# A change to a kernel

A Trainium2 kernel in Tile. Each change is traced through the code before it is run; then its result is given, and at the end why.

## The inputs

From the reference program:

~~~python
D_MODEL = 1024
BATCH = 1
SEQ = 512
DEPTH = 1
N_HEADS = 8
HEAD_DIM = 64
ATTN_WIDTH = N_HEADS * HEAD_DIM
MOBA_BLOCK = 256
MOBA_TOPK = 3
Q_BLOCK = 128
POOL_WINDOWS = (2, 4, 8, 16)
N_POOL_GROUPS = 4
POOL_WIDTH = D_MODEL // 2
POOL_GROUP = POOL_WIDTH // N_POOL_GROUPS
N_BUCKETS = 32
MAX_DISTANCE = 128
D_FF = 2816
CONV_WIDTH = 3
N_BRANCHES = 2
ALPHA = (2.0 * DEPTH) ** 0.25
BETA = (8.0 * DEPTH) ** -0.25
LN_EPS = 1e-5
IN_COLS = 3 * ATTN_WIDTH + POOL_WIDTH + N_BRANCHES * D_MODEL
NEG = -1e30
kernel_name = "hybrid_moba_pool_gated_deepnorm"
_drawn_inputs = setup_inputs
def setup_inputs(seed: int = 0) -> dict:
    key = jax.random.key(seed)
    ks = jax.random.split(key, 20)
    f32 = jnp.float32
    nrm = lambda k, shape, s: jax.random.normal(k, shape, f32) * s
    x = jax.random.normal(ks[0], (BATCH, SEQ, D_MODEL), f32)
    w_in = nrm(ks[1], (DEPTH, D_MODEL, IN_COLS), D_MODEL ** -0.5)
    col_scale = jnp.ones((IN_COLS,), f32).at[2 * ATTN_WIDTH:3 * ATTN_WIDTH].set(BETA)
    w_in = w_in * col_scale
    rel_bias = nrm(ks[2], (N_HEADS, N_BUCKETS), 0.5)
    w_pool_group = nrm(ks[3], (DEPTH, N_POOL_GROUPS, POOL_GROUP, POOL_GROUP), POOL_GROUP ** -0.5)
    pool_scale = 1.0 + nrm(ks[4], (DEPTH, POOL_WIDTH), 0.02)
    w_branch_attn = nrm(ks[5], (DEPTH, ATTN_WIDTH, D_MODEL), ATTN_WIDTH ** -0.5 * BETA)
    w_branch_pool = nrm(ks[6], (DEPTH, POOL_WIDTH, D_MODEL), POOL_WIDTH ** -0.5 * BETA)
    w_out = nrm(ks[7], (DEPTH, D_MODEL, D_MODEL), D_MODEL ** -0.5 * BETA)
    ln1_g = 1.0 + nrm(ks[8], (DEPTH, D_MODEL), 0.02)
    ln1_b = nrm(ks[9], (DEPTH, D_MODEL), 0.02)
    w_ffn_in = nrm(ks[10], (DEPTH, D_MODEL, 2 * D_FF), D_MODEL ** -0.5)
    conv_w = nrm(ks[11], (DEPTH, CONV_WIDTH, D_FF), CONV_WIDTH ** -0.5)
    conv_b = nrm(ks[12], (DEPTH, D_FF), 0.01)
    w_ffn_out = nrm(ks[13], (DEPTH, D_FF, D_MODEL), D_FF ** -0.5 * BETA)
    ln2_g = 1.0 + nrm(ks[14], (DEPTH, D_MODEL), 0.02)
    ln2_b = nrm(ks[15], (DEPTH, D_MODEL), 0.02)
    return {"x": x, "w_in": w_in, "rel_bias": rel_bias, "w_pool_group": w_pool_group,
            "pool_scale": pool_scale, "w_branch_attn": w_branch_attn, "w_branch_pool": w_branch_pool,
            "w_out": w_out, "ln1_g": ln1_g, "ln1_b": ln1_b, "w_ffn_in": w_ffn_in,
            "conv_w": conv_w, "conv_b": conv_b, "w_ffn_out": w_ffn_out,
            "ln2_g": ln2_g, "ln2_b": ln2_b}
def setup_inputs(seed=0):
    import zlib
    import numpy as np
    out = dict(_drawn_inputs(seed))
    spreads = {}
    factors = {'rel_bias': 8.0,
     'pool_scale': 25.232,
     'w_branch_attn': 3.195,
     'ln1_g': 2.857,
     'ln1_b': 2.706,
     'conv_b': 22.808,
     'ln2_g': 8.253,
     'ln2_b': 8.231}
    for name, (base, spread) in spreads.items():
        noise = np.random.default_rng([zlib.crc32(name.encode()), seed]).standard_normal(out[name].shape)
        drawn = base * np.exp(spread * noise) if base else spread * noise
        out[name] = __import__('jax').numpy.asarray(drawn.astype(out[name].dtype))
    for name, factor in factors.items():
        out[name] = (out[name] * factor).astype(out[name].dtype)
    return out
~~~

## The kernel

This version passes the check below.

~~~python
import math
from contextlib import ExitStack
import concourse.bass as bass
import concourse.tile as tile
from concourse import mybir
from concourse._compat import with_exitstack
F32 = mybir.dt.float32
F32R = mybir.dt.float32r
AF = mybir.ActivationFunctionType
ALU = mybir.AluOpType
PSUM = bass.MemoryType.PSUM
P = 128
S = 512
D = 1024
KT = D // P
NT = S // P
H = 8
DH = 64
DFF = 2816
NF = DFF // P
POOL_WINDOWS = (2, 4, 8, 16)
N_BUCKETS = 32
MAX_DISTANCE = 128
ALPHA = 2.0 ** 0.25
EPS = 1e-5
NEG = -1e30
STRIP = 640
PAD = 16
LEAD = 3
RING = 5
TMP = 4
PLAIN = (3, 2)
WARM = 7
KH = NF // 2
TAIL = 8
GSEVEN = 4
SEVEN = tuple(range(4, 18))
AHEAD = {"A": 4, "X": 5, "D": 6}
PRODUCTS = ("T3", "B11", "B21", "T1", "T2", "B22", "T4")
@with_exitstack
def layer_kernel(ctx: ExitStack, tc: tile.TileContext, xT, x, w_v, w_c, rel_bias, invcnt, w_group,
                 pscale, w_br, w_out, lnr, w_fi, convp, w_fo, out):
    nc = tc.nc
    const = ctx.enter_context(tc.tile_pool(name="const", bufs=1))
    wp = ctx.enter_context(tc.tile_pool(name="wp", bufs=1))
    edge = ctx.enter_context(tc.tile_pool(name="edge", bufs=1, side="right"))
    edge.tile([P, 8], F32, name="edge_t")
    actp = ExitStack()
    act = actp.enter_context(tc.tile_pool(name="act", bufs=1, side="right"))
    ps = ctx.enter_context(tc.tile_pool(name="ps", bufs=8, space=PSUM))
    dram = ctx.enter_context(tc.tile_pool(name="dram", bufs=1, space=bass.MemoryType.DRAM))
    def bank(name):
        return ps.tile([P, S], F32, tag="ps", name=name)
    def flip(v):
        (pst, pn), (_, n) = v.ap
        return bass.AP(tensor=v.tensor, offset=v.offset + P - 1, ap=[[pst, pn], [P, n // P], [-1, P]])
    def split(hi, lo, src, copy=None):
        if copy:
            copy(hi, src)
        else:
            nc.scalar.activation(hi, src, AF.Copy)
        state["lo"] = nc.vector.tensor_tensor(lo, src, hi.bitcast(F32), op=ALU.subtract)
        return state["lo"]
    pairs = S // P
    first = {"q": 0, "k": 4, "p": 8, "g": 12}
    chunks = [w_v[c] for c in range(4)]
    at = {}
    pair_of = {}
    def add(key, *tiles):
        at[key] = len(chunks)
        chunks.extend(tiles)
    def add_seven(key, *two):
        pair_of[key] = two
        for q in "AXDY":
            add((*key, q), (key, q))
    for j in PLAIN:
        add(("p", j), w_c[first["p"] + j])
    add_seven(("i", 0), w_c[first["p"]], w_c[first["p"] + 1])
    for p in range(pairs):
        add_seven(("i", 1 + p), w_c[first["q"] + p], w_c[first["k"] + p])
    fill = [("g", 8 * g + f) for f in range(GSEVEN) for g in range(2)]
    for n, j in fill:
        add((n, j), w_c[first[n] + j])
    for f in range(KT - 1):
        add(("br", f), w_br[f])
    for f in range(GSEVEN, KT):
        add_seven(("g", f), w_c[first["g"] + f], w_c[first["g"] + KT + f])
    add(("br", KT - 1), w_br[KT - 1])
    WO0 = len(chunks)
    chunks += [w_out[k * P:(k + 1) * P, :] for k in range(KT)]
    FI0 = len(chunks)
    for f in range(NF):
        if f in SEVEN:
            add_seven(("f", f), w_fi[2 * f], w_fi[2 * f + 1])
        else:
            add(("f", f, "a"), w_fi[2 * f])
            add(("f", f, "u"), w_fi[2 * f + 1])
    FO0 = len(chunks)
    chunks += [(p, c) for p in PRODUCTS for c in range((KH + 1) // 2)]
    ready = {}
    state = {"next": 0, "limit": WO0 - 1}
    def fetch(pool=None, early=None):
        i = state["next"]
        state["next"] = i + 1
        for q, ahead in AHEAD.items():
            while coming[q]:
                key = coming[q][0]
                n, f = key
                if not homes.get((n, q)) or at[n, f, q] > i + (ahead if q != "A" or (n, f - 1) in pair_of else 0):
                    break
                fetch_raw(coming[q].pop(0), q)
        if isinstance(chunks[i], tuple):
            ready[i] = (fetch_fo if i >= FO0 else fetch_seven)(i, *chunks[i])
            return
        raw = wp.tile([P, D], F32, tag="wraw", name=f"wraw{i}", bufs=3)
        if pool is None:
            hi = wp.tile([P, D], F32R, tag="whi", name=f"whi{i}", bufs=RING)
            lo = wp.tile([P, D], F32R, tag="wlo", name=f"wlo{i}", bufs=RING)
        else:
            hi = pool.tile([P, D], F32R, name=f"whi{i}")
            lo = pool.tile([P, D], F32R, name=f"wlo{i}")
        parts = 2 if early else 1
        for c in range(parts):
            sl = slice(c * (D // parts), (c + 1) * (D // parts))
            (nc.scalar if early else nc.sync).dma_start(raw[:, sl], chunks[i][:, sl])
            split(hi[:, sl], lo[:, sl], raw[:, sl], fast if early and c == 0 else None)
            if c == 0 and early:
                early()
        ready[i] = (hi, lo)
    raws = {}
    pending = []
    coming = {q: list(pair_of) for q in "DAX"}
    def araw(f):
        return wp.tile([P, D], F32, tag="wraw", name=f"araw{f}", bufs=3)
    homes = {(n, "A"): araw for n in "igf"}
    def fetch_raw(key, q):
        a, u = pair_of[key]
        r = raws[key, q] = homes[key[0], q](key[1])
        if q == "A":
            nc.sync.dma_start(r, a)
        elif q == "D":
            nc.sync.dma_start(r, u[:, S:])
        else:
            v = r.rearrange("p (a c) -> p a c", a=2)
            (pst, pn), (est, _) = u.ap
            nc.sync.dma_start(v, bass.AP(tensor=u.tensor, offset=u.offset, ap=[[pst, pn], [0, 2], [est, S]]))
            state["acc"] = nc.gpsimd.dma_start(
                v, bass.AP(tensor=a.tensor, offset=a.offset, ap=[[pst, pn], [u.offset + S - a.offset, 2], [est, S]]),
                accum_op=ALU.add)
    def fetch_seven(i, key, q):
        n = S if q == "D" else D
        raw = raws[key, "A" if q == "Y" else q]
        if q == "Y":
            for c, o in ((slice(0, S), raws[key, "X"][:, S:]), (slice(S, D), raw[:, :S])):
                nc.vector.tensor_tensor(raw[:, c], o, raw[:, c], op=ALU.add)
        hi = wp.tile([P, D], F32R, tag="whi", name=f"whi{i}", bufs=RING)[:, :n]
        lo = wp.tile([P, D], F32R, tag="wlo", name=f"wlo{i}", bufs=RING)[:, :n]
        split(hi, lo, raw)
        return hi, lo
    def half(name, sl):
        return w_fo[int(name[1]) - 1, 2 - int(name[2])][:, sl]
    def piece(c):
        return slice(c * D, min((c + 1) * D, KH * S))
    def fetch_fo(i, name, c):
        sl = piece(c)
        n = sl.stop - sl.start
        step = {"T3": "=B11", "B11": "+B12", "T1": "+B22", "T2": "+B21", "T4": None}
        if name in step:
            raw = tw[:, sl]
        else:
            raw = wp.tile([P, D], F32, tag="wraw", name=f"wraw{i}", bufs=3)[:, :n]
            nc.sync.dma_start(raw, half(name, sl))
        hi = wp.tile([P, D], F32R, tag="whi", name=f"whi{i}", bufs=RING)[:, :n]
        lo = wp.tile([P, D], F32R, tag="wlo", name=f"wlo{i}", bufs=RING)[:, :n]
        split(hi, lo, raw)
        then = step.get(name)
        if then and then[0] == "+":
            nc.gpsimd.dma_start(raw, half(then[1:], sl), accum_op=ALU.add)
        elif then:
            nc.sync.dma_start(raw, half(then[1:], sl))
        return hi, lo
    def weights(i):
        while state["next"] <= min(i + LEAD, state["limit"]):
            fetch()
        return ready[i]
    def mm3(out_, w, a, start, stop, pin=False, **kw):
        (wh, wl), (ah, al) = w, a
        ins = nc.tensor.matmul(out_, wh, ah, start=start, stop=False, **kw)
        if pin:
            tc.keep_in_program_order(ins)
        nc.tensor.matmul(out_, wh, al, start=False, stop=False, **kw)
        nc.tensor.matmul(out_, wl, ah, start=False, stop=stop, **kw)
    def split3(v, a):
        return tuple(t.rearrange("p (a c) -> p a c", a=a) for t in v)
    t1, t2 = slice(0, 256), slice(256, 512)
    k1, k2 = slice(0, 4), slice(4, 8)
    parts = ("nT1", "T3", "nT2", "T4")
    def flush():
        if pending:
            pending.pop()()
    def t_form(n, tt, b11, b12, b21, b22):
        if n in ("nT1", "T3"):
            v, a = {"nT1": (b11, b11), "T3": (b12, b22)}[n]
            nc.vector.tensor_tensor(v, a, b12, op=ALU.subtract)
        else:
            v, a = {"nT2": (b22, b11), "T4": (b21, b22)}[n]
            nc.vector.scalar_tensor_tensor(v, a, -1.0, v, op0=ALU.mult, op1=ALU.subtract)
        split(*tt[n], v)
    def s_mm(key, q, part, act_, b, start, pin=False):
        wh, wl = split3(weights(at[(*key, q)]), 4 if q == "D" else KT)
        for k in range(4):
            mm3(b, (wh[:, 4 * part + k, :], wl[:, 4 * part + k, :]), (act_[0][:, k, :], act_[1][:, k, :]),
                start and k == 0, k == 3, pin and k == 0, skip_group_check=not start)
    def seven(key, whole, tt, y, u, done, between=None):
        ba, bb, bc = (bank(f"s{q}{key[0]}{key[1]}") for q in "abc")
        chain, low, c11 = ba[:, 256:], bb[:, :256], bc[:, :256]
        def b_(k, t):
            return whole[0][:, k, t], whole[1][:, k, t]
        s_mm(key, "A", 0, b_(k1, t1), chain, True)
        nc.scalar.activation(y, chain, AF.Copy)
        s_mm(key, "A", 1, b_(k2, t1), c11, True)
        flush()
        s_mm(key, "X", 0, tt["T3"], low, True)
        nc.scalar.activation(u[:, t2], low, AF.Copy)
        s_mm(key, "Y", 0, tt["nT2"], chain, False)
        nc.scalar.activation(u[:, t1], chain, AF.Copy)
        s_mm(key, "D", 0, tt["T4"], low, False)
        nc.vector.tensor_tensor(u[:, t1], u[:, t1], low, op=ALU.add)
        if between:
            between()
        s_mm(key, "X", 1, tt["nT1"], chain, False, between)
        nc.vector.tensor_tensor(u[:, t2], u[:, t2], chain, op=ALU.add)
        state["add"] = nc.vector.tensor_tensor(ba[:, t1], y, c11, op=ALU.add)
        def close():
            s_mm(key, "Y", 1, b_(k2, t2), chain, False, between)
            done(ba, u)
        pending.append(close)
    def fast(hi, src):
        for copy, c in ((nc.vector.tensor_copy, slice(0, 192)), (first_copy, slice(192, 512))):
            copy(hi[:, c], src[:, c])
    def first_copy(hi, src):
        nc.scalar.activation(hi, src, AF.Copy)
    xT_hi = act.tile([P, KT, S], F32R, tag="actT_hi", name="xT_hi")
    xT_lo = act.tile([P, KT, S], F32R, tag="actT_lo", name="xT_lo")
    keepp = ExitStack()
    zT = keepp.enter_context(tc.tile_pool(name="keepz", bufs=1)).tile([P, 4, S], F32, name="zT")
    attn = ExitStack()
    av = attn.enter_context(tc.tile_pool(name="av", bufs=3, side="right", reuse_waits="tile"))
    strips = {}
    wg_raw = av.tile([P, 4, P], F32, tag="strip", name="wg_raw")
    pooling = ExitStack()
    pb = pooling.enter_context(tc.tile_pool(name="pb", bufs=1, side="right", reuse_waits="tile"))
    phase = ExitStack()
    pw = phase.enter_context(tc.tile_pool(name="pw", bufs=1, reuse_waits="tile"))
    pw.tile([P, 16], F32, name="pw_gap")
    ti = {n: tuple(pw.tile([P, 4, 256], F32R, name=f"i{n}_{q}") for q in ("hi", "lo")) for n in parts}
    pw.tile([P, 48], F32, name="pw_gap2")
    xr = [pw.tile([P, 4, S], F32, name=f"xr{n}") for n in range(2)]
    eps_t = const.tile([P, 1], F32, name="eps_t")
    nc.gpsimd.memset(eps_t, EPS)
    dummy = const.tile([P, 1], F32, name="dummy")
    nc.scalar.activation(dummy, eps_t, AF.Copy)
    warm = const.tile([P, S], mybir.dt.bfloat16, name="warm")
    nc.vector.memset(warm, 0.0)
    wb_ = bank("warm_ps")
    for i in range(WARM):
        nc.tensor.matmul(wb_, warm[:, :P], warm, start=True, stop=True)
    def load_x(kt, xk, c=slice(0, S), copy=None):
        state["x"] = nc.sync.dma_start(xk[:, c], xT[kt * P:(kt + 1) * P, c])
        state["xlo"] = split(xT_hi[:, kt, c], xT_lo[:, kt, c], xk[:, c], copy)
    for kt in range(KT):
        xk = xr[kt // 4][:, kt % 4, :]
        if kt == 0:
            load_x(kt, xk, slice(0, 256), nc.vector.tensor_copy)
            fetch(early=lambda: load_x(kt, xk, slice(256, 512), nc.vector.tensor_copy))
        else:
            load_x(kt, xk)
            if kt % 2 == 0:
                fetch()
    behind = ExitStack()
    behind.enter_context(tc.issue_after(state["x"].ins))
    rel = const.tile([H, N_BUCKETS], F32, name="rel")
    nc.sync.dma_start(rel, rel_bias)
    cinv = const.tile([P, PAD], F32, name="cinv")
    nc.sync.dma_start(cinv, bass.AP(tensor=invcnt.tensor, offset=invcnt.offset, ap=[[0, P], [1, PAD]]))
    psc = const.tile([P, 4], F32, name="psc")
    nc.sync.dma_start(psc, pscale)
    cvp = const.tile([P, NF, 4], F32, name="cvp")
    nc.sync.dma_start(cvp, convp)
    ident = const.tile([P, P], F32, name="ident")
    nc.gpsimd.memset(ident, 1.0)
    nc.gpsimd.affine_select(ident, ident, pattern=[[-1, P]], base=0, channel_multiplier=1,
                            compare_op=ALU.is_equal, fill=0.0)
    nc.sync.dma_start(wg_raw, w_group)
    wg_hi, wg_lo = (pb.tile([P, 4, P], F32R, name=f"wg_{q}") for q in ("hi", "lo"))
    split(wg_hi, wg_lo, wg_raw)
    behind.close()
    F_d = dram.tile([H, STRIP], F32, name="F_d")
    def load_strip(h):
        strips[h] = av.tile([P, S], F32, tag="strip", name=f"strip{h}")
        nc.gpsimd.dma_start(strips[h], bass.AP(tensor=F_d.tensor, offset=F_d.offset + h * STRIP,
                                               ap=[[1, P], [1, S]]))
    def make_table():
        F_sb = av.tile([P, S], F32, tag="strip", name="F_sb")
        neg = av.tile([P, S], F32, tag="strip", name="neg")
        nc.gpsimd.memset(neg[:H, :STRIP - S], NEG)
        (pst, pn), _ = rel.ap
        runs, lo_ = _bucket_runs(), 0
        while runs:
            b, n = runs.pop(0)
            step = 0
            if n == 1:
                while runs and runs[0] == [b + n, 1]:
                    step, n = -1, n + 1
                    runs.pop(0)
            at_ = rel.offset + b - step * (n - 1)
            nc.vector.tensor_copy(F_sb[:H, S - lo_ - n:S - lo_],
                                  bass.AP(tensor=rel.tensor, offset=at_, ap=[[pst, pn], [step, n]]))
            lo_ += n
        return F_sb, neg
    def write_table(F_sb, neg):
        nc.gpsimd.dma_start(F_d[:, :S], F_sb[:H, :])
        nc.gpsimd.dma_start(F_d[:, S:], neg[:H, :STRIP - S])
    vv = av.tile([P, NT, H * DH], F32, name="vv", bufs=1)
    bs = [bank(f"v{j}") for j in range(NT)]
    for kt in range(KT):
        wh, wl = split3(weights(kt // 2), 2)
        wh, wl = wh[:, kt % 2, :], wl[:, kt % 2, :]
        xs_ = [(xT_hi[:, kt, j * P:(j + 1) * P], xT_lo[:, kt, j * P:(j + 1) * P]) for j in range(NT)]
        last = kt == KT - 1
        if last:
            for j in range(NT):
                mm3(bs[j], xs_[j], (wh, wl), False, True)
                nc.scalar.activation(vv[:, j, :], bs[j], AF.Copy)
        else:
            for n, (a, b) in enumerate(((0, 0), (1, 0), (0, 1))):
                for j in range(NT):
                    nc.tensor.matmul(bs[j], xs_[j][a], (wh, wl)[b], start=kt == 0 and n == 0, stop=False)
    gslot = {}
    dif = {}
    Q1 = {}
    K1 = {}
    KL = {}
    def head(h, *behind):
        p, e = divmod(h, 2)
        own, oth = slice(e * DH, (e + 1) * DH), slice((1 - e) * DH, (2 - e) * DH)
        qb, kb = raw_q[p], raw_k[p]
        Q1[h] = av.tile([P, S], F32R, tag="q1", name=f"q1_{h}")
        K1[h] = av.tile([P, S], F32R, tag="k1", name=f"k1_{h}")
        KL[h] = av.tile([P, S], F32R, tag="kl", name=f"kl_{h}")
        with ExitStack() as held:
            for ins in behind:
                held.enter_context(tc.issue_after(ins.ins))
            nc.scalar.activation(K1[h][own, :], kb[own, :], AF.Copy, scale=-1.0)
            nc.vector.scalar_tensor_tensor(KL[h][own, :], kb[own, :], -1.0, K1[h][own, :].bitcast(F32),
                                           op0=ALU.mult, op1=ALU.subtract)
            nc.scalar.activation(flip(Q1[h][own, :]), qb[own, :], AF.Copy, scale=DH ** -0.5)
            nc.vector.scalar_tensor_tensor(flip(Q1[h][oth, :]), qb[own, :], DH ** -0.5,
                                           flip(Q1[h][own, :]).bitcast(F32), op0=ALU.mult, op1=ALU.subtract)
        for t in (K1[h], KL[h]):
            nc.sync.dma_start(t[oth, :].bitcast(F32), t[own, :].bitcast(F32))
    sums = {}
    def pool_sum(j, b, sign=1.0, eng=None):
        eng = eng or nc.gpsimd
        w = POOL_WINDOWS[j]
        pt = pb.tile([P, PAD + S], F32, tag="tmp", name=f"pt{j}", bufs=TMP)
        nc.gpsimd.memset(pt[:, :PAD], 0.0)
        nc.scalar.activation(pt[:, PAD:], b, AF.Copy, scale=sign)
        cur, sh = pt, 1
        while sh < w:
            nxt = pb.tile([P, PAD + S], F32, tag="tmp", name=f"pw{j}_{sh}", bufs=TMP)
            o = 2 * sh - 1
            eng.tensor_tensor(nxt[:, o:], cur[:, o:], cur[:, o - sh:PAD + S - sh], op=ALU.add)
            cur, sh = nxt, 2 * sh
        sums[j] = pt, cur
    def pool_dif(j, *behind):
        w = POOL_WINDOWS[j]
        pt, cur = sums.pop(j)
        with ExitStack() as held:
            for ins in behind:
                held.enter_context(tc.issue_after(ins.ins))
            d = pb.tile([P, S], F32, tag="tmp", name=f"dif{j}", bufs=TMP)
            nc.vector.scalar_tensor_tensor(d, cur[:, PAD:], 1.0 / w, pt[:, PAD:], op0=ALU.mult, op1=ALU.subtract)
            nc.vector.tensor_tensor(d[:, :w - 1], cur[:, PAD:PAD + w - 1], cinv[:, :w - 1], op=ALU.mult)
            nc.vector.tensor_tensor(d[:, :w - 1], d[:, :w - 1], pt[:, PAD:PAD + w - 1], op=ALU.subtract)
            dd = pb.tile([P, 2, S], F32R, tag="dif", name=f"difs{j}", bufs=2)
            dif[j] = dd[:, 0, :], dd[:, 1, :]
            split(*dif[j], d)
    def pool_out(j):
        b = bank(f"zb{j}")
        mm3(b, (wg_hi[:, j, :], wg_lo[:, j, :]), dif[j], True, True)
        nc.scalar.activation(zT[:, j, :], b, AF.Copy, scale=psc[:, j:j + 1])
    def in_tile(kind, j):
        wh, wl = split3(weights(at[kind, j]), KT)
        b = bank(f"{kind}{j}")
        for kt in range(KT):
            mm3(b, (wh[:, kt, :], wl[:, kt, :]), (xT_hi[:, kt, :], xT_lo[:, kt, :]), kt == 0, kt == KT - 1)
        if kind == "p":
            pool_sum(j, b, eng=nc.vector if j == PLAIN[0] else None)
        else:
            gslot[j] = gates[:, len(gslot), :]
            nc.vector.tensor_copy(gslot[j], b)
    with tc.issue_after(state["xlo"].ins):
        t_form(parts[0], ti, xr[0][:, :, t1], xr[0][:, :, t2], xr[1][:, :, t1], xr[1][:, :, t2])
    for n in parts[1:]:
        t_form(n, ti, xr[0][:, :, t1], xr[0][:, :, t2], xr[1][:, :, t1], xr[1][:, :, t2])
    with tc.issue_after(state["lo"].ins):
        table = make_table()
    homes["i", "X"] = lambda n: xr[0][:, n % 2 * 2:n % 2 * 2 + 2, :].rearrange("p a c -> p (a c)")
    homes["i", "D"] = lambda n: xr[1][:, n % 2, :]
    raw_q = {}
    raw_k = {}
    in_tile("p", PLAIN[0])
    pool_dif(PLAIN[0])
    in_tile("p", PLAIN[1])
    def heads_done(p, ba):
        raw_q[p] = av.tile([P, S], F32, tag="rq", name=f"rq{p}")
        state["copy"] = nc.scalar.activation(raw_q[p], ba, AF.Copy)
    Ps = {}
    nms = {}
    exps = {}
    PTs = {}
    offs = [0, P, 3 * P, 6 * P]
    def scores(h):
        if h + 2 < H:
            load_strip(h + 2)
        pp = aw.tile([P, 10 * P], F32, tag="pp", name=f"pp{h}")
        nm = aw.tile([P, NT], F32, tag="nm", name=f"nm{h}")
        rs = aw.tile([P, NT], F32, tag="rs", name=f"rs{h}")
        b01 = bank(f"sc{h}_01")
        dst = [b01[:, :2 * P], b01[:, 2 * P:], bank(f"sc{h}_2")[:, :3 * P], bank(f"sc{h}_3")]
        for i in range(NT):
            n = max(2, i + 1) * P
            q = slice(i * P, (i + 1) * P)
            nc.tensor.matmul(dst[i], Q1[h][:, q], K1[h][:, :n], start=True, stop=False)
            nc.tensor.matmul(dst[i], Q1[h][:, q], KL[h][:, :n], start=False, stop=True)
        for i in range(NT):
            n = (i + 1) * P
            nc.vector.tensor_tensor_reduce(out=pp[:, offs[i]:offs[i] + n], in0=dst[i][:, :n],
                                           in1=strips[h][:, S - n:], scale=1.0, scalar=-3.0e38,
                                           op0=ALU.add, op1=ALU.max, accum_out=nm[:, i:i + 1])
        nms[h] = nc.vector.tensor_scalar(nm, nm, -1.0, None, op0=ALU.mult)
        for i in range(NT):
            n = (i + 1) * P
            exps[h] = nc.scalar.activation(pp[:, offs[i]:offs[i] + n], pp[:, offs[i]:offs[i] + n], AF.Exp,
                                           bias=nm[:, i:i + 1], accum_out=rs[:, i:i + 1])
        nc.vector.reciprocal(rs, rs)
        for i in range(NT):
            n = (i + 1) * P
            nc.gpsimd.tensor_scalar(pp[:, offs[i]:offs[i] + n], pp[:, offs[i]:offs[i] + n], rs[:, i:i + 1], 1.0,
                                    op0=ALU.mult, op1=ALU.mult)
        Ps[h] = pp
    for n in range(1 + pairs):
        if n == 0:
            u, done = xr[1][:, 3, :], lambda ba, u: pool_sum(0, ba)
        else:
            u = raw_k[n - 1] = av.tile([P, S], F32, tag="rk", name=f"rk{n - 1}")
            done = lambda ba, u, p=n - 1: heads_done(p, ba)
        seven(("i", n), (xT_hi, xT_lo), ti, xr[1][:, 2, n % 2 * 256:n % 2 * 256 + 256], u, done)
        if n == 0:
            pool_dif(PLAIN[1], state["add"])
            with tc.issue_after(state["acc"].ins):
                write_table(*table)
        elif n == 1:
            pool_dif(0, state["add"])
            pool_sum(1, xr[1][:, 3, :], -1.0)
            for j in PLAIN:
                pool_out(j)
        elif n == 2:
            pool_dif(1, state["add"])
            with tc.issue_after(state["acc"].ins):
                load_strip(0)
                load_strip(1)
            head(0, state["add"], state["copy"])
        elif n == 3:
            pool_out(0)
            pool_out(1)
            head(1, state["add"], state["copy"])
            pooling.close()
            aw = attn.enter_context(tc.tile_pool(name="aw", bufs=3, side="right", reuse_waits="tile"))
            scores(0)
    phase.close()
    keep = keepp.enter_context(tc.tile_pool(name="keep", bufs=1, reuse_waits="tile"))
    gates = keep.tile([P, 2 * GSEVEN, S], F32, name="gates")
    oT = keep.tile([P, 4, S], F32, name="oT")
    zT_hi = keep.tile([P, 4, S], F32R, name="zT_hi")
    zT_lo = keep.tile([P, 4, S], F32R, name="zT_lo")
    ap = attn.enter_context(tc.tile_pool(name="ap", bufs=2, reuse_waits="tile"))
    toff = {0: 0, 1: S, 3: S + 3 * P, 2: 2 * S}
    def trans(h):
        pp = Ps[h]
        PT = ap.tile([P, 10 * P], F32, tag="PT", name=f"PT{h}")
        bk = [bank(f"tr{h}_{n}") for n in range(3)]
        for kb in (0, 1, 3, 2):
            o = toff[kb]
            for i in range(kb, NT):
                c = o + (i - kb) * P
                nc.tensor.transpose(bk[c // S][:, c % S:c % S + P], pp[:, offs[i] + kb * P:offs[i] + (kb + 1) * P],
                                    ident)
        nc.scalar.activation(PT[:, :S], flip(bk[0]), AF.Copy)
        nc.vector.tensor_copy(PT[:, S:2 * S], flip(bk[1]))
        nc.vector.tensor_copy(PT[:, 2 * S:], flip(bk[2][:, :2 * P]))
        PTs[h] = PT
    def pv(p):
        b = bank(f"ob{p}")
        for kb in range(NT):
            n = (NT - kb) * P
            for e in range(2):
                h = 2 * p + e
                nc.tensor.matmul(b[e * DH:(e + 1) * DH, kb * P:], vv[:, kb, h * DH:(h + 1) * DH],
                                 PTs[h][:, toff[kb]:toff[kb] + n], start=kb == 0, stop=kb == NT - 1)
        state["o"] = nc.scalar.activation(oT[:, p, :], b, AF.Copy)
    scores(1)
    for h in range(H):
        if h + 2 < H:
            head(h + 2, nms[h], exps[h])
        if h < H - 1:
            in_tile(*fill.pop(0))
            flush()
        if h + 2 < H:
            scores(h + 2)
        trans(h)
        if h >= 4:
            with tc.issue_after(nms[h].ins), tc.issue_after(exps[h].ins):
                split(zT_hi[:, h - 4, :], zT_lo[:, h - 4, :], zT[:, h - 4, :])
        if h == H - 1:
            in_tile(*fill.pop(0))
        if h % 2:
            pv(h // 2)
    attn.close()
    bra = ExitStack()
    bp = bra.enter_context(tc.tile_pool(name="bp", bufs=1, reuse_waits="tile"))
    oT_hi = bp.tile([P, 4, S], F32R, name="oT_hi")
    oT_lo = bp.tile([P, 4, S], F32R, name="oT_lo")
    more = bp.tile([P, 4, S], F32, name="more")
    for k in range(4):
        split(oT_hi[:, k, :], oT_lo[:, k, :], oT[:, k, :])
    gxs = ExitStack()
    gx = gxs.enter_context(tc.tile_pool(name="gx", bufs=1, reuse_waits="tile"))
    gx.tile([P, 16], F32, name="gx_gap")
    tg = {"nT1": tuple(gx.tile([P, 4, 256], F32R, name=f"gnT1_{q}") for q in ("hi", "lo"))}
    gx.tile([P, 304], F32, name="gx_gap2")
    qraw = [gx.tile([P, D], F32, name=f"quad{n}") for n in range(4)]
    for n in parts[1:]:
        tg[n] = tuple(gx.tile([P, 4, 256], F32R, name=f"g{n}_{q}") for q in ("hi", "lo"))
    quads = [t.rearrange("p (k t) -> p k t", k=4) for t in qraw]
    for n, (k, t) in enumerate(((k1, t1), (k1, t2), (k2, t1), (k2, t2))):
        nc.gpsimd.dma_start(quads[n], xT[k.start * P:k.stop * P, t].rearrange("(k p) t -> p k t", p=P))
    state["limit"] = WO0 - 1
    branch = {}
    mts = {}
    def br_mm(f, br, b=None, ks=range(4), pin=False):
        wh, wl = split3(weights(at["br", f]), KT)
        b = b or bank(f"br{f}_{br}")
        for k in ks:
            src = (zT_hi[:, k, :], zT_lo[:, k, :]) if br else (oT_hi[:, k, :], oT_lo[:, k, :])
            mm3(b, (wh[:, 4 * br + k, :], wl[:, 4 * br + k, :]), src, k == 0, k == 3, pin and k == ks[0])
        return b
    def merged(f, a, b):
        nc.gpsimd.tensor_tensor(a, b, a, op=ALU.add)
        mts[f] = a
    unused = [more[:, n, :] for n in range(4)]
    forms = list(parts)
    for f in range(KT - 1):
        if f < GSEVEN:
            with tc.issue_after(state["o"].ins):
                for g in range(2):
                    nc.scalar.activation(gslot[8 * g + f], gslot[8 * g + f], AF.Sigmoid)
        for br in (1, 0):
            b = br_mm(f, br)
            if f < GSEVEN:
                t = gslot[8 * br + f]
                nc.vector.tensor_tensor(t, t, b, op=ALU.mult)
            else:
                t = branch[f, br] = unused.pop(0)
                nc.scalar.activation(t, b, AF.Copy)
        if f < GSEVEN:
            merged(f, gslot[f], gslot[8 + f])
            unused.append(gslot[8 + f])
        if f and forms:
            t_form(forms[0], tg, *quads)
            forms.pop(0)
            if not forms:
                homes["g", "X"] = lambda f: qraw[1 + 2 * (f % 2)]
                homes["g", "D"] = lambda f: qraw[2][:, f % 2 * S:(f % 2 + 1) * S]
    def gate_done(f, ba, u):
        if f < KT - 1:
            for br, v, scale in ((0, ba, 1.0), (1, u, -1.0)):
                nc.scalar.activation(v, v, AF.Sigmoid, scale=scale)
                nc.vector.tensor_tensor(branch[f, br], branch[f, br], v, op=ALU.mult)
            merged(f, branch[f, 0], branch[f, 1])
        else:
            for br, v, scale in ((0, ba, 1.0), (1, u, -1.0)):
                gslot[8 * br + f] = unused.pop(0)
                nc.scalar.activation(gslot[8 * br + f], v, AF.Sigmoid, scale=scale)
    last_bank = []
    def first_half():
        last_bank.append(br_mm(KT - 1, 1, None, range(2), True))
    for f in range(GSEVEN, KT):
        if f == KT - 1:
            state["limit"] = WO0 + RING - 1
        own = slice(f % 2 * 256, f % 2 * 256 + 256)
        seven(("g", f), (xT_hi, xT_lo), tg, zT[:, 0, own], qraw[0][:, f % 2 * S:(f % 2 + 1) * S],
              lambda ba, u, f=f: gate_done(f, ba, u), first_half if f == KT - 1 else None)
    bz = br_mm(f, 1, last_bank[0], range(2, 4), True)
    flush()
    gxs.close()
    ext = actp.enter_context(tc.tile_pool(name="ext", bufs=1, side="right"))
    mx_hi = act.tile([P, KT, S], F32R, tag="actT_hi", name="mx_hi")
    mx_lo = act.tile([P, KT, S], F32R, tag="actT_lo", name="mx_lo")
    for k in range(KT - 1):
        split(mx_hi[:, k, :], mx_lo[:, k, :], mts[k])
    for br, b in ((1, bz), (0, br_mm(f, 0, pin=True))):
        nc.vector.tensor_tensor(gslot[8 * br + f], gslot[8 * br + f], b, op=ALU.mult)
    merged(f, gslot[f], gslot[8 + f])
    split(mx_hi[:, f, :], mx_lo[:, f, :], mts[f])
    bra.close()
    keepp.close()
    hw = ctx.enter_context(tc.tile_pool(name="hw", bufs=1, reuse_waits="tile"))
    xs = hw.tile([P, NT, D], F32, name="xs")
    for i in range(NT):
        nc.gpsimd.dma_start(xs[:, i, :], x[i * P:(i + 1) * P, :])
    def ln_rows(r):
        t = hw.tile([P, 2, D], F32, tag="lnb", name=f"lnb{r}")
        nc.gpsimd.dma_start(t, bass.AP(tensor=lnr.tensor, offset=lnr.offset + r * D, ap=[[0, P], [D, 2], [1, D]]))
        nc.gpsimd.tensor_scalar(t[:, 0, :], t[:, 0, :], -0.5, None, op0=ALU.mult)
        return t
    lnb = ln_rows(0)
    ypool = ctx.enter_context(tc.tile_pool(name="ypool", bufs=1, reuse_waits="tile"))
    ytiles = [ypool.tile([P, S], F32, name=f"y{j}") for j in range(2)]
    hp = ExitStack()
    hTp = hp.enter_context(tc.tile_pool(name="hTp", bufs=1, reuse_waits="tile"))
    hT_hi = hTp.tile([P, KT, S], F32R, name="hT_hi")
    hT_lo = hTp.tile([P, KT, S], F32R, name="hT_lo")
    hr = ExitStack()
    hraw = hr.enter_context(tc.tile_pool(name="hr", bufs=1, reuse_waits="tile")).tile([P, KT, S], F32, name="hraw")
    st = const.tile([P, NT, 4, 6], F32, name="st")
    mv = const.tile([P, NT, 2], F32, name="mv")
    rstd = const.tile([P, NT, 2], F32, name="rstd")
    def add_residual(i, c0, c1, b):
        sl = xs[:, i, c0:c1]
        nc.vector.scalar_tensor_tensor(sl, sl, ALPHA, b, op0=ALU.mult, op1=ALU.add)
        for q in range(c0 // 256, c1 // 256):
            nc.vector.bn_stats(st[:, i, q, :], xs[:, i, q * 256:(q + 1) * 256])
    def moments(i):
        mu, var = mv[:, i, 0:1], mv[:, i, 1:2]
        nc.vector.bn_aggr(mv[:, i, :], st[:, i].rearrange("p a b -> p (a b)"))
        nc.scalar.activation(rstd[:, i, 0:1], var, AF.Sqrt, bias=eps_t)
        shifted = st[:, i, 0, 0:1]
        nc.vector.tensor_scalar(shifted, var, EPS, None, op0=ALU.add)
        return mu, shifted
    def invert(i, var, pin=lambda ins: ins):
        r, t = rstd[:, i, 0:1], rstd[:, i, 1:2]
        pin(nc.vector.reciprocal(r, r))
        pin(nc.vector.scalar_tensor_tensor(t, r, var, r, op0=ALU.mult, op1=ALU.mult))
        pin(nc.vector.scalar_tensor_tensor(t, t, 3.0, r, op0=ALU.subtract, op1=ALU.mult))
        return t
    def centre(i, c, mu):
        return nc.vector.scalar_tensor_tensor(xs[:, i, c], xs[:, i, c], mu, lnb[:, 0, c],
                                              op0=ALU.subtract, op1=ALU.mult)
    def rescale(i, c, r):
        return nc.vector.scalar_tensor_tensor(xs[:, i, c], xs[:, i, c], r, lnb[:, 1, c], op0=ALU.mult, op1=ALU.add)
    left, right, most, rest = (slice(a, b) for a, b in ((0, 512), (512, D), (512, 768), (768, D)))
    def scale_out(i):
        mu, var = moments(i)
        centre(i, slice(0, D), mu)
        r = invert(i, var)
        nc.scalar.activation(xs[:, i, :], xs[:, i, :], AF.Copy, scale=r)
        nc.gpsimd.dma_start(out[i * P:(i + 1) * P, :], xs[:, i, :], accum_op=ALU.add)
    def share_out(i):
        mu, var = moments(i)
        centre(i, slice(0, D), mu)
        r = invert(i, var)
        nc.scalar.activation(xs[:, i, right], xs[:, i, right], AF.Copy, scale=r)
        rescale(i, left, r)
        nc.gpsimd.tensor_tensor(xs[:, i, right], xs[:, i, right], lnb[:, 1, right], op=ALU.add)
    def finish(i):
        pin = tc.keep_in_program_order
        mu, var = moments(i)
        pin(centre(i, right, mu))
        r = invert(i, var, pin)
        nc.scalar.activation(xs[:, i, rest], xs[:, i, rest], AF.Copy, scale=r)
        pin(centre(i, left, mu))
        nc.gpsimd.tensor_tensor(xs[:, i, rest], xs[:, i, rest], lnb[:, 1, rest], op=ALU.add)
        pin(rescale(i, left, r))
        pin(rescale(i, most, r))
    def ln1_vec(i, wb):
        for n in range(2):
            add_residual(i, n * 512, (n + 1) * 512, wb[n])
        mu, var = moments(i)
        for c in (left, right):
            centre(i, c, mu)
        r = invert(i, var)
        for c in (left, right):
            rescale(i, c, r)
    def ln1_T(i):
        for n in range(2):
            b = bank(f"ht{i}_{n}")
            for k in range(4):
                kt = 4 * n + k
                nc.tensor.transpose(b[:, k * P:(k + 1) * P], xs[:, i, kt * P:(kt + 1) * P], ident)
            b = b.rearrange("p (a c) -> p a c", a=4)
            split(hT_hi[:, 4 * n:4 * n + 4, i * P:(i + 1) * P], hT_lo[:, 4 * n:4 * n + 4, i * P:(i + 1) * P], b)
            nc.scalar.activation(hraw[:, 4 * n:4 * n + 4, i * P:(i + 1) * P], b, AF.Copy)
    def wo_mm(wb, i, k):
        wh, wl = ready[WO0 + k]
        t = slice(i * P, (i + 1) * P)
        for n in range(2):
            c = slice(n * 512, (n + 1) * 512)
            mm3(wb[n], (mx_hi[:, k, t], mx_lo[:, k, t]), (wh[:, c], wl[:, c]), k == 0, k == KT - 1)
    wb = {i: [bank(f"wo{i}_{n}") for n in range(2)] for i in range(2)}
    for k in range(KT):
        while state["next"] < min(WO0 + KT, WO0 + k + 1 + LEAD):
            fetch(ext if state["next"] >= WO0 + RING else None)
        for i in range(2):
            wo_mm(wb[i], i, k)
    ln1_vec(0, wb[0])
    ln1_vec(1, wb[1])
    wb[2] = [bank(f"wo2_{n}") for n in range(2)]
    for k in range(KT):
        wo_mm(wb[2], 2, k)
    ln1_T(0)
    ln1_T(1)
    ln1_vec(2, wb[2])
    wb[3] = [bank(f"wo3_{n}") for n in range(2)]
    for k in range(KT):
        wo_mm(wb[3], 3, k)
        if k < RING:
            state["limit"] = FI0 + k
            fetch()
    ln1_vec(3, wb[3])
    def fi_mm(j, b, t):
        wh, wl = split3(weights(at["f", j // 2, "au"[j % 2]]), KT)
        for kt in range(KT):
            mm3(b[:, t], (wh[:, kt, :], wl[:, kt, :]), (hT_hi[:, kt, t], hT_lo[:, kt, t]), kt == 0, kt == KT - 1)
    def gated(j, a, u, sign=None):
        y = ytiles[j % 2]
        nc.scalar.activation(y, a, AF.Identity, bias=cvp[:, j, 3:4], scale=cvp[:, j, 2:3])
        nc.vector.scalar_tensor_tensor(y[:, 1:], a[:, :S - 1], cvp[:, j, 1:2], y[:, 1:], op0=ALU.mult, op1=ALU.add)
        nc.vector.scalar_tensor_tensor(y[:, 2:], a[:, :S - 2], cvp[:, j, 0:1], y[:, 2:], op0=ALU.mult, op1=ALU.add)
        nc.scalar.activation(y, y, AF.Gelu)
        if sign:
            nc.vector.scalar_tensor_tensor(fT[:, j, :], y, sign, u, op0=ALU.mult, op1=ALU.mult)
        else:
            nc.vector.tensor_tensor(fT[:, j, :], y, u, op=ALU.mult)
    def side(kh, c, t):
        return fT[:, kh * KH + c.start:kh * KH + c.stop, t]
    def side_split(n, c, src):
        split(sd[n][0][:, c, :], sd[n][1][:, c, :], src)
    def rd(c):
        return rb if c.start == 8 else ra[:, c, :]
    actp.close()
    fw = ctx.enter_context(tc.tile_pool(name="fw", bufs=1, side="right", reuse_waits="tile"))
    fT = fw.tile([P, NF, S], F32, name="fT")
    spp = ExitStack()
    sp = spp.enter_context(tc.tile_pool(name="sp", bufs=1, side="right", reuse_waits="tile"))
    tt = {n: tuple(sp.tile([P, 4, 256], F32R, name=f"{n}_{q}") for q in ("hi", "lo"))
          for n in ("nT1", "T3", "nT2", "T4")}
    sp.tile([P, 48], F32, name="sp_gap")
    NC = (KH + 1) // 2
    cuts = [slice(k, min(k + 4, KH)) for k in range(0, KH, 4)]
    hb = {}
    for j in range(RING):
        hb[j] = bank(f"fi{j}")
        fi_mm(j, hb[j], t1)
        if j == 0:
            ln1_T(2)
        elif j == RING - 2:
            ln1_T(3)
    for j in range(RING):
        state["limit"] = FI0 + RING + j
        fi_mm(j, hb[j], t2)
        if j % 2:
            gated(j // 2, hb[j - 1], hb[j])
    for n in parts:
        t_form(n, tt, *(hraw[:, k, t] for k in (k1, k2) for t in (t1, t2)))
    state["limit"] = len(chunks) - 1
    hr.close()
    xus = ExitStack()
    xu = xus.enter_context(tc.tile_pool(name="xu", bufs=1, reuse_waits="tile"))
    homes["f", "X"] = lambda f: xu.tile([P, D], F32, tag="xraw", name=f"xraw{f}", bufs=2)
    homes["f", "D"] = lambda f: xu.tile([P, S], F32, tag="draw", name=f"draw{f}", bufs=2)
    last = max(SEVEN)
    for f in range(RING // 2, last + 1):
        if f in SEVEN:
            y = xu.tile([P, 256], F32, tag="p1", name=f"p1f{f}", bufs=2)
            seven(("f", f), (hT_hi, hT_lo), tt, y, fT[:, f, :], lambda ba, u, f=f: gated(f, ba, u, -1.0))
            continue
        for j in range(max(RING, 2 * f), 2 * f + 2):
            hb[j] = bank(f"fi{j}")
            fi_mm(j, hb[j], slice(0, S))
            flush()
        gated(f, hb[2 * f], hb[2 * f + 1])
    spread = []
    for f in range(last + 1, NF):
        for j in range(2 * f, 2 * f + 2):
            hb[j] = bank(f"fi{j}")
            fi_mm(j, hb[j], slice(0, S))
            if pending:
                pending.pop()()
                xus.close()
                spp.close()
                sq = ctx.enter_context(tc.tile_pool(name="sq", bufs=1, side="right", reuse_waits="tile"))
                tw = sq.tile([P, KH * S], F32, name="tw")
                sd = [tuple(sq.tile([P, KH, 256], F32R, name=f"sd0_{q}") for q in ("hi", "lo"))]
                rb = sq.tile([P, 3, 256], F32, name="rb")
                ra = hw.tile([P, 8, 256], F32, tag="lnb", name="ra")
                pieces = list(range(NC))
                early = list(cuts)
            elif pieces:
                c = piece(pieces.pop(0))
                nc.sync.dma_start(tw[:, c], half("B22", c))
                nc.gpsimd.dma_start(tw[:, c], half("B12", c), accum_op=ALU.add)
        gated(f, hb[2 * f], hb[2 * f + 1])
        if early:
            c = early.pop(0)
            nc.vector.tensor_tensor(rd(c), side(0, c, t1), side(0, c, t2), op=ALU.subtract)
            side_split(0, c, rd(c))
            spread.append(c)
        for c in list(spread):
            if f >= KH + c.stop - 1 and (f > last + 1):
                spread.remove(c)
                nc.vector.tensor_tensor(side(0, c, t2), side(1, c, t2), side(0, c, t2), op=ALU.subtract)
                nc.vector.scalar_tensor_tensor(rd(c), side(1, c, t2), -1.0, rd(c),
                                               op0=ALU.mult, op1=ALU.subtract)
    assert not pieces and not early and not spread
    nc.scalar.activation(dummy, cvp[:, 0, :1], AF.Sqrt, bias=eps_t, scale=0.0)
    hp.close()
    fp = ctx.enter_context(tc.tile_pool(name="fp", bufs=1, reuse_waits="tile"))
    sd.append(tuple(fp.tile([P, KH, 256], F32R, name=f"sd1_{q}") for q in ("hi", "lo")))
    def prep_b22(c):
        nc.vector.scalar_tensor_tensor(rd(c), rd(c), -1.0, side(1, c, t1), op0=ALU.mult, op1=ALU.subtract)
        side_split(1, c, rd(c))
    prep = [lambda c: side_split(1, c, side(0, c, t1)),
            lambda c: side_split(0, c, side(1, c, t1)),
            lambda c: side_split(1, c, side(0, c, t2)),
            lambda c: side_split(0, c, rd(c)),
            prep_b22,
            lambda c: side_split(0, c, side(1, c, t2)),
            None]
    def operands(n, i, k):
        wh, wl = ready[FO0 + n * NC + k // 2]
        o = (k % 2) * S
        t = slice(i * P, (i + 1) * P)
        h, l = sd[n % 2]
        return (h[:, k, t], l[:, k, t]), wh[:, o:o + S], wl[:, o:o + S]
    def fo_mm(n, b, i, k, start, stop, c=slice(0, S), skip=False):
        a, wh, wl = operands(n, i, k)
        mm3(b, a, (wh[:, c], wl[:, c]), start, stop, skip_group_check=skip)
    def product(n, bs, start=True):
        for k in range(KH):
            if k % 2 == 0:
                weights(FO0 + n * NC + k // 2)
            if prep[n] and k % 4 == 1:
                prep[n](cuts[k // 4])
            for i in range(2):
                fo_mm(n, bs[i], i, k, start and k == 0, k == KH - 1, skip=not start)
    def gather(i, c0, c1, b, sign, first, last):
        sl = xs[:, i, c0:c1]
        if first:
            nc.vector.scalar_tensor_tensor(sl, sl, ALPHA, b, op0=ALU.mult,
                                           op1=ALU.add if sign > 0 else ALU.subtract)
        else:
            nc.vector.tensor_tensor(sl, sl, b, op=ALU.add if sign > 0 else ALU.subtract)
        if last:
            for q in range(c0 // 256, c1 // 256):
                nc.vector.bn_stats(st[:, i, q, :], xs[:, i, q * 256:(q + 1) * 256])
    def gather_all(bs, *parts):
        for i in range(2):
            for row, col, sign, first, last in parts:
                gather(2 * row + i, col * S, (col + 1) * S, bs[i], sign, first, last)
    def store(i):
        for eng, cs in ((nc.sync, left), (nc.scalar, right)):
            eng.dma_start(out[i * P:(i + 1) * P, cs], xs[:, i, cs])
    bank_a, bank_d, bank_e = ([bank(f"fo{q}{i}") for i in range(2)] for q in "ade")
    bank_b = [bank(f"fob{i}") for i in range(2)]
    product(0, bank_e)
    gather_all(bank_e, (1, 0, -1, True, False))
    gather(3, S, D, bank_e[1], 1, True, False)
    product(1, bank_a)
    gather_all(bank_a, (0, 1, 1, True, False))
    product(2, bank_b)
    gather_all(bank_b, (0, 1, 1, False, True))
    product(3, bank_d)
    gather_all(bank_d, (1, 0, -1, False, False))
    product(4, bank_a, False)
    gather_all(bank_a, (0, 0, -1, True, False), (1, 0, -1, False, True))
    gather(2, S, D, bank_a[0], 1, True, False)
    gather(3, S, D, bank_a[1], 1, False, False)
    product(5, bank_d, False)
    lnb = ln_rows(2)
    for i in range(2):
        nc.sync.dma_start(out[i * P:(i + 1) * P, :], lnb[:, 1, :])
    gather_all(bank_d, (0, 0, -1, False, True))
    for i in range(2):
        scale_out(i)
    cut = [bank(f"fo_cut{c}") for c in range(2)]
    def last_mm(k, c):
        fo_mm(6, cut[c][:, :256], 1, k, k == 0, k == KH - 1, slice(c * 256, (c + 1) * 256))
    kc = KH - TAIL
    for k in range(KH):
        if k % 2 == 0:
            weights(FO0 + 6 * NC + k // 2)
        fo_mm(6, bank_e[0], 0, k, False, k == KH - 1, skip=True)
        if k < kc:
            last_mm(k, 0)
            last_mm(k, 1)
    gather(2, S, D, bank_e[0], 1, False, True)
    share_out(2)
    store(2)
    for c in range(2):
        for k in range(kc, KH):
            last_mm(k, c)
        gather(3, S + c * 256, S + c * 256 + 256, cut[c][:, :256], 1, False, True)
    finish(3)
    store(3)
def _bucket_runs():
    b = _bucket_of_dist()
    runs = []
    for v in b:
        if runs and runs[-1][0] == v:
            runs[-1][1] += 1
        else:
            runs.append([int(v), 1])
    return runs
def _bucket_of_dist():
    import numpy as np
    n = np.arange(S)
    max_exact = N_BUCKETS // 2
    nf = np.maximum(n, 1).astype(np.float64)
    large = max_exact + np.floor(np.log(nf / max_exact) / math.log(MAX_DISTANCE / max_exact)
                                 * (N_BUCKETS - max_exact) + 1e-9).astype(np.int64)
    return np.where(n < max_exact, n, np.minimum(large, N_BUCKETS - 1))
def kernel(x, w_in, rel_bias, w_pool_group, pool_scale, w_branch_attn, w_branch_pool, w_out, ln1_g, ln1_b,
           w_ffn_in, conv_w, conv_b, w_ffn_out, ln2_g, ln2_b):
    import numpy as np
    import concourse.bacc as bacc
    from concourse.bass_utils import run_bass_kernel_spmd
    c = np.ascontiguousarray
    x2 = np.asarray(x)[0]
    wi = np.asarray(w_in)[0]
    def cols(w):
        k, n = w.shape
        return c(w.reshape(k // P, P, n // P, P).transpose(2, 1, 0, 3)).reshape(n // P, P, k)
    fi = np.asarray(w_ffn_in)[0]
    fi = np.stack([fi[:, :DFF].reshape(D, NF, P), fi[:, DFF:].reshape(D, NF, P)], axis=2).reshape(D, 2 * DFF)
    fo = np.asarray(w_ffn_out)[0]
    arrays = {
        "xT": c(x2.T),
        "x": c(x2),
        "w_v": c(wi[:, 1024:1536].reshape(4, 2, P, 512).transpose(0, 2, 1, 3)).reshape(4, P, D),
        "w_c": cols(np.concatenate([wi[:, :1024], wi[:, 1536:]], axis=1)),
        "rel_bias": np.asarray(rel_bias),
        "invcnt": (1.0 / np.arange(1, PAD + 1, dtype=np.float32)).reshape(1, PAD),
        "w_group": c(np.asarray(w_pool_group)[0].transpose(1, 0, 2)),
        "pscale": c(np.asarray(pool_scale)[0].reshape(4, P).T),
        "w_br": cols(np.concatenate([np.asarray(w_branch_attn)[0], np.asarray(w_branch_pool)[0]], axis=0)),
        "w_out": c(np.asarray(w_out)[0]),
        "lnr": c(np.stack([np.asarray(a)[0] for a in (ln1_g, ln1_b, ln2_g, ln2_b)])),
        "w_fi": cols(fi),
        "convp": c(np.concatenate([np.asarray(conv_w)[0], np.asarray(conv_b)], axis=0)
                   .reshape(4, NF, P).transpose(2, 1, 0)),
        "w_fo": c(fo.reshape(2, KH, P, 2, S).transpose(0, 3, 2, 1, 4)).reshape(2, 2, P, KH * S),
    }
    nc = bacc.Bacc("TRN2", target_bir_lowering=False, num_devices=1)
    args = {n: nc.dram_tensor(f"in_{n}", a.shape, mybir.dt.from_np(a.dtype), kind="ExternalInput").ap()
            for n, a in arrays.items()}
    out = nc.dram_tensor("out_0", (S, D), F32, kind="ExternalOutput").ap()
    with tile.TileContext(nc, schedule_with_timeline_sim=True) as tc:
        layer_kernel(tc, out=out, **args)
    r = run_bass_kernel_spmd(nc, [{f"in_{n}": a for n, a in arrays.items()}], core_ids=[0])
    return r.results[0]["out_0"].reshape(1, S, D)
~~~

## The check

Each version is built for the chip and then run in the instruction-level simulator with its race detector on. The run must end, and the outputs must be finite and agree with the reference within bounds. A version can fail by a data race, a semaphore race, a deadlock, NaN or inf, wrong values, a read of memory that it has not written, or a refusal by the build. The simulator fills memory that was never written with NaN and refuses most reads of bytes that still belong to an earlier tile. Tile gives a tile its slot at its first write; tiles of one tag take their slots in the order in which the code first writes them, while other ready work may be reordered; a deadlock over slots is found when the kernel is built.

## Change 1, to the kernel above

~~~diff
--- before.py
+++ after.py
@@ -106,6 +106,8 @@
             while coming[q]:
                 key = coming[q][0]
                 n, f = key
+                if (n, f, q) == ("i", 1, "X"):
+                    ahead = 3
                 if not homes.get((n, q)) or at[n, f, q] > i + (ahead if q != "A" or (n, f - 1) in pair_of else 0):
                     break
                 fetch_raw(coming[q].pop(0), q)
@@ -370,7 +372,7 @@
         while sh < w:
             nxt = pb.tile([P, PAD + S], F32, tag="tmp", name=f"pw{j}_{sh}", bufs=TMP)
             o = 2 * sh - 1
-            eng.tensor_tensor(nxt[:, o:], cur[:, o:], cur[:, o - sh:PAD + S - sh], op=ALU.add)
+            state["sum"] = eng.tensor_tensor(nxt[:, o:], cur[:, o:], cur[:, o - sh:PAD + S - sh], op=ALU.add)
             cur, sh = nxt, 2 * sh
         sums[j] = pt, cur
     def pool_dif(j, *behind):
@@ -411,6 +413,8 @@
     raw_q = {}
     raw_k = {}
     in_tile("p", PLAIN[0])
+    behind_sum = ExitStack()
+    behind_sum.enter_context(tc.issue_after(state["sum"].ins))
     pool_dif(PLAIN[0])
     in_tile("p", PLAIN[1])
     def heads_done(p, ba):
@@ -458,16 +462,18 @@
             done = lambda ba, u, p=n - 1: heads_done(p, ba)
         seven(("i", n), (xT_hi, xT_lo), ti, xr[1][:, 2, n % 2 * 256:n % 2 * 256 + 256], u, done)
         if n == 0:
-            pool_dif(PLAIN[1], state["add"])
+            behind_sum.close()
             with tc.issue_after(state["acc"].ins):
                 write_table(*table)
         elif n == 1:
+            pool_out(PLAIN[0])
+            pool_dif(PLAIN[1], state["add"])
             pool_dif(0, state["add"])
             pool_sum(1, xr[1][:, 3, :], -1.0)
-            for j in PLAIN:
-                pool_out(j)
+            add1 = state["add"]
         elif n == 2:
-            pool_dif(1, state["add"])
+            pool_out(PLAIN[1])
+            pool_dif(1, add1)
             with tc.issue_after(state["acc"].ins):
                 load_strip(0)
                 load_strip(1)
~~~

### Trace

1. The hunks, in order.
 - `fetch`: for key `("i", 1, "X")`, `ahead` becomes 3 in place of 5. It touches when `xr[0][:, 2:4, :]` is refilled.
 - `pool_sum`: the window add is also kept in `state["sum"]`. Tag `tmp`, operands unchanged.
 - After `in_tile("p", 3)`: `behind_sum` opens `tc.issue_after(state["sum"].ins)` over `pool_dif(3)`, `in_tile("p", 2)` and the first `seven`.
 - n == 0: `pool_dif(PLAIN[1], ...)`, that is `pool_dif(2)`, is gone; `behind_sum.close()` stands there. Tags `tmp` and `dif`.
 - n == 1: `pool_out(3)` comes first, then `pool_dif(2)`, `pool_dif(0)`, `pool_sum(1)`; the loop over both `pool_out` calls goes; `add1` is kept.
 - n == 2: `pool_out(2)` is added, and `pool_dif(1)` goes behind `add1`.

2. Hunk 1: does the X tile of pair 1 still arrive before its reader? Chunks 0 to 3 are `w_v`, 4 is `("p", 3)`, 5 is `("p", 2)`, 6 to 9 are i0 A, X, D, Y, and 10 to 13 are i1 A, X, D, Y. So `at["i", 1, "X"]` is 11, and the test `11 > i + 3` stops blocking at i = 8 where it used to at i = 6. `fetch_seven` reads `raws[key, "X"]` at i = 11, after that. The changed `ahead` persists for the rest of that inner loop, so `("i", 2, "X")`, at 15, is tested with 3: `15 > 8 + 3` breaks. The next call sets `ahead` anew from `AHEAD.items()` and admits pair 2 at i = 10, as before. Closed by `for q, ahead in AHEAD.items()`.

3. Is `state["acc"]` at the end of n == 0 a traced instruction? During `seven(("i", 0), ...)` the D call asks for `weights(8)`, which fetches up to chunk 11, so i = 8 has run and pair 1's accumulate DMA is traced. `write_table` has its predecessor.

4. Hunks 2 and 3: which instruction is the anchor? `in_tile("p", 3)` calls `pool_sum(3, b, eng=nc.vector)`, and the last trip (sh = 8) leaves the Vector add in `state["sum"]`. The context is entered with that object, so later overwrites by the GpSimd adds of `pool_sum(2)` do not move it. Could the edges form a cycle? Each edge goes from a later Vector instruction to this earlier add. The add needs chunk 4's `whi` and `wlo`, traced before it, the Scalar copy of the bank and `tmp` slots. `weights(4)` already fetches through chunk 7, outside the block. `whi` has `RING` = 5 buffers, and chunk 5's to 7's splits do not wait on the block. Nothing here closes on itself.

5. Tag `tmp` in `pb`, `bufs=TMP`, TMP = 4, through j = 3. `pool_sum(3)` has w = 16: `pt3`, then `pw3_1`, `pw3_2`, `pw3_4`, `pw3_8`, five tiles. Is four enough? `pw3_1` is last read by the add that writes `pw3_2`, so its slot is free before `pw3_8` is written; at that write `pt3`, `pw3_4` and `pw3_8` are needed. Then `dif3` is written while `pt3` and `pw3_8` live: three. After `split(*dif[3], d)` all three can go. This part closes.

6. `pool_sum(2)`, w = 8: `pt2`, `pw2_1`, `pw2_2`, `pw2_4`. It ends with `sums[j] = pt, cur`, that is `pt2` and `pw2_4`. Both are read next only in `pool_dif(2)`. Two slots stay held.

7. When does `pool_sum(0)` run in trace order? `seven` for n = 0 appends `close` to `pending`; `seven` for n = 1 calls `flush()` after its second A product. That runs `done(ba, u)` with `lambda ba, u: pool_sum(0, ba)`. With w = 2 it writes `pt0` and `pw0_1`, and keeps both in `sums[0]`. In the version before, `pool_dif(2)` came at n == 0, ahead of this flush, so `pt2`, `pw2_4` and `dif2` were finished with. Now `pool_dif(2)` comes after the whole of `seven(("i", 1), ...)`.

8. Count after the flush: `pt2`, `pw2_4`, `pt0`, `pw0_1`. That is four live tiles on four slots. The next first write with tag `tmp` is `d = pb.tile([P, S], F32, tag="tmp", name=f"dif{j}", bufs=TMP)` in `pool_dif(2)`, written by `nc.vector.scalar_tensor_tensor(d, cur[:, PAD:], 1.0 / w, pt[:, PAD:], ...)`. Which of the four can be released first?
 - `pw2_4` is `cur` of that very instruction, and again of the next `tensor_tensor` into `d[:, :w - 1]`.
 - `pt2` is read by that instruction and by the subtraction after it.
 - `pt0` and `pw0_1` are read only by `pool_dif(0)`, traced after `pool_dif(2)`.

9. Can reordering free a slot? Tiles of one tag are first written in code order, so `dif0` cannot take a slot before `dif2`. Even if it could, `dif0` needs a fifth slot as well, while its sources `pt0` and `pw0_1` are held. The writes of `pt0` and `pw0_1` likewise precede that of `dif2`. So the write of `dif2` waits for a release that only itself or its successors bring about. This is a cycle over slots, with no dependence on timing.

10. Does a different reading of the sizes help? `tmp` tiles are `[P, PAD + S]` and `[P, S]`, one tag, every slot the size of the largest; `bufs` is 4 in each call. No other call gives more. The cycle stands.

11. Remaining places. Tag `dif` has `bufs=2`: `difs3` is read by `pool_out(3)`, now traced before `difs2`; `difs2` by `pool_out(2)` at n == 2, before `difs1`; `difs0` by `pool_out(0)` at n == 3. At most two live, so this tag closes. The PSUM banks `zb3` and `zb2` are one of eight each, evacuated by the Scalar copy into `zT`. All Vector and PSUM uses are the old operand forms. `add1` is `seven` 1's Vector add and exists before n == 2.

12. Weighing: fetch timing, issue edges, `dif` slots and banks hold. The `tmp` tag needs a fifth slot at `dif2` on every schedule, and the build meets it while allocating slots, before anything runs. The forecast is a deadlock found at build.

Verdict before the run: it deadlocks (chance of passing: 3 in 100).

### Result

The version deadlocked.

~~~text
DeadlockException: Deadlock detected!
Tile dif2_668 (needed by I-669, InstTensorScalarPtr from kernel.py::385) is waiting for a slot of tag 'tmp' of pool 'pb' (bufs=4); all of that tag's slots are held by pt0_588, pt2_426, pw0_1_591, pw2_4_433.
Tile strip3_1131 (needed by I-1132, InstDMACopy from kernel.py::303) is waiting for a slot of tag 'strip' of pool 'av' (bufs=3); all of that tag's slots are held by strip0_820, strip1_822, strip2_970.
Tile wraw28_1074 (needed by I-1077, InstDMACopy from kernel.py::127) is waiting for a slot of tag 'wraw' of pool 'wp' (bufs=3); all of that tag's slots are held by araw4_738, wraw26_1049, wraw27_1068.
Tile whi23_899 (needed by I-901, InstActivation from kernel.py::61) is waiting for a slot of tag 'whi' of pool 'wp' (bufs=5); all of that tag's slots are held by whi18_743, whi19_760, whi20_764, whi21_839, whi22_882.
If the tiles on a line above must be live at the same time, raise bufs= for their tag or give some of them another tag.
  line 975, in kernel: with tile.TileContext(nc, schedule_with_timeline_sim=True) as tc:
~~~

## Trying a fix

Steps 8 and 9 found it: `dif2_668` waits at I-669 for a fifth `tmp` slot while `pt2_426`, `pw2_4_433`, `pt0_588` and `pw0_1_591` hold all four (bufs=4). The repair forms each difference inside its own window sum, needing no fifth slot and keeping the deferral.

~~~diff
--- before.py
+++ after.py
@@ -382,7 +382,8 @@
             for ins in behind:
                 held.enter_context(tc.issue_after(ins.ins))
-            d = pb.tile([P, S], F32, tag="tmp", name=f"dif{j}", bufs=TMP)
-            nc.vector.scalar_tensor_tensor(d, cur[:, PAD:], 1.0 / w, pt[:, PAD:], op0=ALU.mult, op1=ALU.subtract)
-            nc.vector.tensor_tensor(d[:, :w - 1], cur[:, PAD:PAD + w - 1], cinv[:, :w - 1], op=ALU.mult)
+            d = cur[:, PAD:]
+            nc.vector.scalar_tensor_tensor(d[:, w - 1:], d[:, w - 1:], 1.0 / w, pt[:, PAD + w - 1:],
+                                           op0=ALU.mult, op1=ALU.subtract)
+            nc.vector.tensor_tensor(d[:, :w - 1], d[:, :w - 1], cinv[:, :w - 1], op=ALU.mult)
             nc.vector.tensor_tensor(d[:, :w - 1], d[:, :w - 1], pt[:, PAD:PAD + w - 1], op=ALU.subtract)
             dd = pb.tile([P, 2, S], F32R, tag="dif", name=f"difs{j}", bufs=2)
~~~

At most four `tmp` tiles are now needed together; `pool_dif(2)` releases `pt2` and `pw2_4`, and `pool_dif(0)` releases the other pair before `pool_sum(1)` needs three slots. The head and the tail of `d` are disjoint, so the first `w - 1` sums stay intact until `cinv` scales them. Each in-place output matches its input exactly. No space is added. The remaining risk is a second scheduling cycle hidden behind this one; the `dif` slots count two. Chance of passing: 88 in 100.

The patched version passed the check.

The pass confirms that four `tmp` slots are enough once the difference has no tile of its own; the patched version was not run on a chip. The patch cures the fault and keeps the later `pool_dif(2)`. It gives up the unmodified window sum, whose slot now stays held until `split` has read the difference. The fetch and `behind_sum` hunks were not tested alone, so neither is proven necessary.

## Why change 1 failed

The rule that decides the case is in the check's text: a tile gets its slot at its first write, and tiles of one tag are first written in code order, so no reordering could let `dif2` take a slot ahead of `pt0` and `pw0_1`. Before the change, `pool_dif(PLAIN[1], state["add"])` at n == 0 stood in the code before the `flush()` of the second `seven`, so `dif2` took its slot while only `pt2` and `pw2_4` had to be kept.

On a chip. The build stops while the instructions are being ordered, so no program exists and nothing reaches a chip.

The trace in hindsight. Steps 7 to 9 decided it.

Step 3 is false in "the D call asks for `weights(8)`, which fetches up to chunk 11". `in_tile("p", 2)` already calls `weights(5)`, which reaches chunk 5 + 3 = 8, and the Y product, issued before D, calls `weights(9)`, which reaches 12, so the D call fetches nothing. Its conclusion that `state["acc"]` is traced in time stands; the X product's `weights(7)` has by then also traced pair 2's accumulate, and that is the one `write_table` goes behind.

The patched version keeps the changed fetch distance, issue edges and `dif` order and passes, so together they are compatible with the check.

To carry over. When a consumer is moved past code that first writes tiles of its tag, flushed deferred work included, list the tiles of that tag still live at the new place, and check that the consumer's own first write leaves the total within `bufs`, or that one of those tiles can be released without waiting for that write.
